# A change to a kernel

A Trainium2 kernel in raw Bass. Each change is traced through the code before it is run; then its result is given, and at the end why.

## The inputs

From the reference program:

~~~python
D_MODEL = 1024
BATCH = 1
SEQ = 512
DEPTH = 2
EPS = 1e-6
MLA_HEADS = 4
MLA_NOPE = 128
MLA_ROPE = 64
MLA_V = 128
MLA_Q_RANK = 384
MLA_KV_RANK = 256
MLA_ROPE_BASE = 10000.0
Q_BLOCK = 128
GLA_HEADS = 4
GLA_DK = 32
GLA_DV = 64
GLA_GATE_RANK = 16
GLA_GATE_NORM = 16.0
GLA_CHUNK = 64
RET_HEADS = 4
RET_DK = 32
RET_DV = 64
RET_CHUNK = 64
RET_ROPE_BASE = 10000.0
D_MIX = MLA_HEADS * MLA_V + GLA_HEADS * GLA_DV + RET_HEADS * RET_DV
IN_SIZES = (MLA_Q_RANK, MLA_KV_RANK, MLA_ROPE,
            GLA_HEADS * GLA_DK, GLA_HEADS * GLA_DK, GLA_HEADS * GLA_DV, GLA_GATE_RANK, GLA_HEADS * GLA_DV,
            RET_HEADS * RET_DK, RET_HEADS * RET_DK, RET_HEADS * RET_DV, RET_HEADS * RET_DV)
D_IN = sum(IN_SIZES)
D_FF = 2816
CONV_W = 3
DEPTH_2 = 1
HEAD_DIM = 64
BRANCH_WIDTH = D_MODEL // 2
A_GROUPS = ((128, 1), (512, 4), (2048, 16))
A_HEADS = BRANCH_WIDTH // HEAD_DIM
B_HEADS = BRANCH_WIDTH // HEAD_DIM
B_KV_HEADS = B_HEADS // 4
M_HEADS = 4
N_MEM = 256
def setup_inputs(seed=0):
    out = dict(first_inputs(seed))
    for name, value in second_inputs(seed + 1).items():
        if name != "x":
            out[name + "_2"] = value
    return out
def setup_inputs(seed=0):
    import zlib
    import numpy as np
    out = dict(_drawn_inputs(seed))
    spreads = {}
    factors = {'mla_q_norm': 3.836,
     'gla_b_gate': 8.0,
     'gla_out_norm': 7.28,
     'ret_out_norm': 7.267,
     'ffn_norm': 2.8,
     'ffn_conv_b': 3.773,
     'q_norm_2': 8.0,
     'k_norm_2': 8.0,
     'g_mem_2': 4.842}
    for name, (base, spread) in spreads.items():
        noise = np.random.default_rng([zlib.crc32(name.encode()), seed]).standard_normal(out[name].shape)
        drawn = base * np.exp(spread * noise) if base else spread * noise
        out[name] = __import__('jax').numpy.asarray(drawn.astype(out[name].dtype))
    for name, factor in factors.items():
        out[name] = (out[name] * factor).astype(out[name].dtype)
    return out
~~~

## The kernel

This version passes the check below. Parts that the changes do not touch are left out, as marked.

~~~python
import math
from collections import defaultdict
from contextlib import ExitStack
from functools import partial
import numpy as np
import concourse.bass as bass
from concourse import mybir
F32 = mybir.dt.float32
F32R = mybir.dt.float32r
BF16 = mybir.dt.bfloat16
U8 = mybir.dt.uint8
ALU = mybir.AluOpType
# ... lines 13 to 18 left out
KD = D // P
# ... lines 20 to 49 left out
CREDIT = {"w_split": 2, "tile_done": 1, "x_down": 1, "sq_sum": KD}
def constants():
# ... lines 52 to 61 left out
    sel = [np.zeros((P, P), f) for _ in range(2)]
# ... lines 63 to 104 left out
def build(nc, A, out, PER):
    ctx = ExitStack()
    sems = {}
    def sem(name):
        if name not in sems:
            sems[name] = ctx.enter_context(nc.semaphore(name))
        return sems[name]
    with ctx:
        def sb(name, shape, dt=F32):
            return ctx.enter_context(nc.sbuf_tensor(name, shape, dt))
        x_t = sb("x_t", [P, KD, S])
        w_raw = sb("w_raw", [P, 2, 2048])
        w_hi, w_lo = sb("w_hi", [P, 2, 2048], F32R), sb("w_lo", [P, 2, 2048], F32R)
# ... lines 118 to 181 left out
        gt_hi, gt_lo = at("gt_hi", 0, [P, 4, S], F32R), at("gt_lo", 8, [P, 4, S], F32R)
# ... lines 183 to 214 left out
        fulls2 = [at("full0", 90, [P, S])[:], at("full1", 94, [P, S])[:]]
# ... lines 216 to 221 left out
        def upto(eng, name, k=None):
            k = count[name] if k is None else k
            return layer[eng] * PER.get(name, 0) + CREDIT.get(name, 0) + k
        def tick(name, by=1):
            count[name] += by
            return by
# ... lines 228 to 231 left out
        def wsrc(name, l, c0, n, k0=0, k=None):
# ... lines 233 to 255 left out
        def two(name, c0, n=256, k0=0, k=None):
            return (k or A[name].shape[1] // P, [(0, wsrc(name, 0, c0, n, k0, k))])
        def second_chunks():
            out = []
            for hp in range(4):
                for gi in range(A_GROUPS):
                    c0 = (gi * A_HEADS + 2 * hp) * HD
                    out.append((KD, [(0, wsrc("w_in_2", 0, AQ + c0, P)), (P, wsrc("w_in_2", 0, AK + c0, P))]))
                if hp == 0:
# ... lines 265 to 267 left out
            def merge(br, b):
                for m in range(4):
                    out.append(two("w_in_2", MG + b * D + m * 256))
                    out.append(two(br, m * 256))
            out.extend(two("w_in_2", BQ + i * 256) for i in range(3))
            gate(GA)
            merge("w_br_a_2", 0)
# ... lines 275 to 277 left out
            merge("w_br_b_2", 1)
            gate(GM)
            merge("w_br_m_2", 2)
            out.extend(two("w_out_2", i * 256) for i in range(4))
            return out
        second = second_chunks()
        C2_V = 3
        C2_QK = 6
        C2_BQ = C2_QK + 12
        C2_GA = C2_BQ + 3
        C2_MA = C2_GA + 2
        C2_GB = C2_MA + 8
        C2_MQ = C2_GB + 2
        C2_KV = C2_MQ + 2
        C2_MB = C2_KV + 4
        C2_GM = C2_MB + 8
        C2_MM = C2_GM + 2
        C2_OUT = C2_MM + 8
        assert len(second) == C2_OUT + 4
        bank2 = [0 if C2_QK + 3 <= t // 2 < C2_GA else
                 (0, 3)[t % 2] if C2_GA <= t // 2 < C2_MQ or C2_MB <= t // 2 < C2_MM else t % 4
                 for t in range(2 * len(second))]
# ... lines 300 to 307 left out
        def mla_groups():
            groups = []
            for t in range(NT):
                insts = []
                for h in range(HEADS):
                    L, lo = (t + 1) * P, 64 * (h % 2)
                    q0 = t * P
                    score = [(0, L, qn[:, h, q0:q0 + P], kn[:, h, 0:L], True, False),
                             (0, L, qr[lo:lo + 64, h // 2, q0:q0 + P], kr[lo:lo + 64, 0:L], False, True)]
# ... lines 317 to 324 left out
        def a_pairs():
            pairs = []
            for hp in range(A_HEADS // 2):
                buf = qk[:, hp % 2]
                for r in range(RES):
                    own = slice(r * P, r * P + P)
                    score = [(0, S, lambda lo, b=buf, o=own: (b[lo:lo + 64, 0, o], b[lo:lo + 64, 1, :]))]
                    for gi in (1, 2):
                        score.append((S + (gi - 1) * P, P,
                                      lambda lo, b=buf, o=own, g=gi: (b[lo:lo + 64, 2 * g, o], b[lo:lo + 64, 2 * g + 1, o])))
                    pv = []
                    for e in range(2):
                        vcol = lambda gi: slice((gi * A_HEADS + 2 * hp + e) * HD, (gi * A_HEADS + 2 * hp + e + 1) * HD)
# ... lines 338 to 340 left out
        def b_pairs():
            pairs = []
            for hp in range(B_HEADS // 2):
                j = hp // 2
                for r in range(RES):
                    score = [(0, S, lambda lo, hp=hp, j=j, r=r: (q_b[lo:lo + 64, hp, r * P:r * P + P], k_b[lo:lo + 64, j, :]))]
# ... lines 347 to 351 left out
        def m_groups():
            groups = []
            for r in range(RES):
                insts = []
                for h in range(M_HEADS):
                    score = [(0, N_MEM, q_m[:, h, r * P:r * P + P], km[:, h, :], True, True)]
                    insts.append(Inst(N_MEM, score, None, [vm[:, c, h * P:h * P + P] for c in range(2)], h * P, P))
                groups.append((insts, o_br[:, r, :].rearrange("p (h d) -> p h d", h=M_HEADS)))
            return groups
# ... lines 361 to 372 left out
        def att_pe(pe, groups, probs, probs_t, fill={}, early={}, roped={}):
            base, obase = att_base["pe"], att_base["pe_o"]
            insts = [i for g_, _ in groups for i in g_]
# ... lines 376 to 393 left out
            def values(i):
# ... lines 395 to 398 left out
                for k, v in enumerate(it.pv):
# ... lines 400 to 405 left out
            for i in range(n):
# ... lines 407 to 413 left out
                if i in fill:
                    fill[i]()
# ... lines 416 to 418 left out
        def att_act(act, groups, pr, pt, fill={}):
            base = att_base["act"]
            insts = [i for g_, _ in groups for i in g_]
# ... lines 422 to 427 left out
            for i, it in enumerate(insts):
# ... lines 429 to 433 left out
                if i:
                    copy(i - 1)
                    if i - 1 in fill:
                        fill[i - 1]()
            copy(len(insts) - 1)
            if len(insts) - 1 in fill:
                fill[len(insts) - 1]()
            att_base["act"] += len(insts)
        def att_dve(dve, groups, fill={}, early={}):
            base, vbase = att_base["dve"], att_base["dve_pv"]
            insts = [i for g_, _ in groups for i in g_]
            banks = score_banks(insts)
            size = len(groups[0][0])
            def norm(q):
                dve.wait_ge(sem("pv"), upto(dve, "pv", vbase + (q + 1) * size))
                c = 16 + (q * size) % 16
                r = stats[:, 32:32 + size]
                dve.reciprocal(r, stats[:, c:c + size]).then_inc(sem("rinv"), tick("rinv"))
                dve.wait_ge(sem("rinv"), upto(dve, "rinv"))
                it = groups[q][0][0]
                src = ps[:, O_BANK, it.o_col:it.o_col + size * it.o_width].rearrange("p (h d) -> p h d", h=size)
                dve.tensor_tensor(groups[q][1], src, r.unsqueeze(2).to_broadcast([P, size, it.o_width]),
                                            ALU.mult).then_inc(sem("o_norm"), tick("o_norm"))
                dve.wait_ge(sem("o_norm"), upto(dve, "o_norm"))
            for i, it in enumerate(insts):
                dve.wait_ge(sem("score"), upto(dve, "score", base + i + 1))
                if it.mask is not None:
                    c0, table = it.mask
                    n = table.shape[-1]
                    part = wide_ps(banks[i % len(banks)], c0 + n)[:, c0:c0 + n]
                    dve.tensor_tensor(part, part, table, ALU.add).then_inc(sem("masked"), tick("masked"))
                    dve.wait_ge(sem("masked"), upto(dve, "masked"))
                if i - 2 in early:
                    early[i - 2]()
                c = i % 16
                dve.tensor_reduce(stats[:, c:c + 1], wide_ps(banks[i % len(banks)], it.width), AX.X, ALU.max,
                                            negate=True).then_inc(sem("nmax"), tick("nmax"))
                dve.wait_ge(sem("nmax"), upto(dve, "nmax"))
                if i - 2 in fill:
                    fill[i - 2]()
                if i % size == 1 and i > 1:
                    norm(i // size - 1)
            norm(len(groups) - 1)
            for i in (len(insts) - 2, len(insts) - 1):
                if i in fill:
                    fill[i]()
            att_base["dve"] += len(insts)
            att_base["dve_pv"] += len(insts)
        def pair_pe(pe, pairs, bank, ring, probs, probs_t, inv, fill={}, early=None, roped={}):
# ... lines 483 to 523 left out
            def slot(k):
                for f in fill.get(k, ()):
# ... lines 526 to 542 left out
        def pair_act(act, pairs, bank, pr, pt, norm, fill={}):
# ... lines 544 to 562 left out
            def slot(k):
                for f in fill.get(k, ()):
# ... lines 565 to 580 left out
        def pair_dve(dve, pairs, bank, inv, norm, fill={}):
            base, hbase = att_base["dve"], att_base["dve_pair"]
            def reduce(p, e):
                i, n = base + 2 * p + e, pairs[p].width
                c = (2 * p + e) % 16
                part = wide_ps(bank(p, e), n)
                dve.wait_ge(sem("score"), upto(dve, "score", i + 1))
                if pairs[p].mask is not None:
                    dve.tensor_tensor(part, part, pairs[p].mask, ALU.add).then_inc(sem("masked"), tick("masked"))
                    dve.wait_ge(sem("masked"), upto(dve, "masked"))
                dve.tensor_reduce(stats[:, c:c + 1], part, AX.X, ALU.max, negate=True).then_inc(sem("nmax"), tick("nmax"))
# ... lines 592 to 606 left out
            def slot(k):
                for f in fill.get(k, ()):
# ... lines 609 to 628 left out
        def norm_sq(act, tiles, buf):
            for k, t in enumerate(tiles):
                act.activation(buf[k], t, ACT.Square).then_inc(sem("sq"), tick("sq"))
                act.wait_ge(sem("sq"), upto(act, "sq"))
        def norm_stat(pe, first, tiles, bank, weights=None):
            for i, t in enumerate(tiles):
                pe.wait_ge(sem("sq"), upto(pe, "sq", first + i + 1))
                n = t.shape[-1]
                ins = pe.matmul(ps[:, bank, 0:n], weights if weights is not None else ones[:, :], t,
                                start=(i == 0), stop=(i == len(tiles) - 1))
            ins.then_inc(sem("stat"), tick("stat"))
        def sum_stat(pe, k):
            pe.wait_ge(sem("sq_sum"), upto(pe, "sq_sum", k))
            pe.matmul(ps[:, STAT_BANK, :], ones[:, :], rms_a[:], start=True, stop=True).then_inc(sem("stat"), tick("stat"))
        def norm_factor(act, first, bank, dim, dst):
            act.wait_ge(sem("stat"), upto(act, "stat", first + 1))
            n = dst.shape[-1]
            act.activation(dst, ps[:, bank, 0:n], ACT.Ln, bias=eps[:, 0:1], scale=1.0 / dim).then_inc(sem("log_ms"), tick("log_ms"))
            act.wait_ge(sem("log_ms"), upto(act, "log_ms"))
            act.activation(dst, dst, ACT.Exp, scale=-0.5).then_inc(sem("rms"), tick("rms"))
            act.wait_ge(sem("rms"), upto(act, "rms"))
        def parts_act(act, first, hi, fulls, start=0):
            for k, t in enumerate(hi, start):
# ... lines 652 to 658 stand in the diff
                dve.tensor_tensor(lo[k], fulls[k % 2], hi[k].bitcast(F32), ALU.subtract).then_inc(sem("h_lo"), tick("h_lo"))
                dve.wait_ge(sem("h_lo"), upto(dve, "h_lo"))
            for k in range(n):
# ... lines 662 to 667 stand in the diff
                if k == 0:
                    dve.wait_ge(sem("rms"), upto(dve, "rms", stat_no + 1))
                dve.scalar_tensor_tensor(dst, tiles[k], gain[:, k:k + 1], factor, ALU.mult, ALU.mult).then_inc(sem("h_full"), tick("h_full"))
                dve.wait_ge(sem("h_full"), upto(dve, "h_full"))
            return full
        def product(pe, dst, lhs, rhs, order, first=True, last=True, ready=None):
            for j, k in enumerate(order):
                (lh, ll), (rh, rl) = lhs(k), rhs(k)
                if ready is not None:
                    pe.wait_ge(sem("h_lo"), upto(pe, "h_lo", ready + j + 1))
                pe.matmul(dst, lh, rh, start=first and j == 0, stop=False)
                pe.matmul(dst, lh, rl, start=False, stop=False)
                ins = pe.matmul(dst, ll, rh, start=False, stop=last and j == len(order) - 1)
            return ins
        def features(pe, slot, half, K, hi, lo, bank, cols=P, n=S, k0=0, first=True, last=True, ready=None, order=None):
            wh, wl = slot_view(w_hi, slot, K), slot_view(w_lo, slot, K)
            c = slice(half * P, half * P + cols)
            return product(pe, ps[0:cols, bank, 0:n], lambda k: (wh[:, k, c], wl[:, k, c]),
                           lambda k: (hi[:, k0 + k, :], lo[:, k0 + k, :]), order or range(K), first, last, ready)
        def two_tiles(pe, slot, K, hi, lo, banks, widths, ready, order=None, before={}, turn=None):
            wh, wl = slot_view(w_hi, slot, K), slot_view(w_lo, slot, K)
            order = order or range(K)
            for j, k in enumerate(order):
# ... lines 691 to 693 left out
                for half in range(2):
                    c, dst = slice(half * P, half * P + widths[half]), ps[0:widths[half], banks[half], :]
                    last = j == len(order) - 1
                    pe.matmul(dst, wh[:, k, c], hi[:, k, :], start=j == 0, stop=False)
                    pe.matmul(dst, wh[:, k, c], lo[:, k, :], start=False, stop=False)
                    ins = pe.matmul(dst, wl[:, k, c], hi[:, k, :], start=False, stop=last)
                    if last:
                        ins.then_inc(sem("tile_done"), tick("tile_done"))
        def tokens(pe, slot, half, K, hi, lo, bank, tiles=(0, 1), c0=0, n=256, ready=None):
            wh, wl = slot_view(w_hi, slot, K), slot_view(w_lo, slot, K)
            for j, t in enumerate(tiles):
                ins = product(pe, ps[:, bank, j * n:j * n + n],
                              lambda k: (hi[:, k, t * P:t * P + P], lo[:, k, t * P:t * P + P]),
# ... lines 707 to 709 left out
        SLOT_A = [(0, 0, 1, 2, 2, 3, 4, 4, 5, 6, 6, 7), range(8, 20), range(20, 32),
                  (32, 33, 34, 35, 36, 37, 39, 40, 42, 43, 45, 46)]
        UNITS_B = [(k, part) for k in range(4, 16) for part in ((0, 1) if k % 4 < 2 else (None,))]
        SLOTS_B = sorted([3 * p + 1 for p in range(PAIRS - 1)] + [3 * p + 2 for p in (3, 7, 11)])
        SLOT_B = dict(zip(SLOTS_B, UNITS_B))
        def slots(*pairs_):
            out = defaultdict(list)
            for k, f in pairs_:
                out[k].append(f)
            return out
        FILL_M = {k: k for k in range(16)}
# ... lines 721 to 728 left out
        x1 = [qk[:, j // 6, j % 6] for j in range(KD)]
        fulls3 = [qk[:, 1, 2], qk[:, 1, 3]]
        heads16 = lambda t, d: t.rearrange("p t (h d) -> p (t h) d", d=d)
        SPLIT_K = [K for K, _ in layer_chunks(0)] + [KD, KD]
# ... lines 733 to 738 left out
        def _(sp):
# ... lines 740 to 748 left out
            def load(c, slot, parts, K):
                sp.wait_ge(sem("w_split"), upto(sp, "w_split", c - 1))
                for c0, src in parts:
                    n = src.shape[-1]
                    sp.dma_start(slot_view(w_raw, slot, K)[:, :, c0:c0 + n], src).then_inc(sem(f"w_loaded{slot}"), 16)
            with sp.Fori(0, DEPTH) as l:
                layer[sp] = l
                for c, (K, parts) in enumerate(layer_chunks(l)):
# ... lines 757 to 760 left out
                with sp.Fori(0, KF // 2) as i:
                    for s in range(2):
                        f = 2 * i + s
                        sp.wait_ge(sem("w_split"), upto(sp, "w_split", C_UP + f - 1))
                        for half in range(2):
                            src = A["ffn_w_up"][bass.ds(l, 1), :, bass.ds(f * P + half * FF, P)]
                            sp.dma_start(slot_view(w_raw, s, KD)[:, :, half * P:half * P + P],
                                         src.rearrange("a (k p) n -> p (a k) n", p=P)).then_inc(sem(f"w_loaded{s}"), 16)
                with sp.Fori(0, 2) as i:
                    for j in range(6):
                        m, kg = 2 * i + j // 3, j % 3
                        sp.wait_ge(sem("w_split"), upto(sp, "w_split", C_DOWN + 6 * i + j - 1))
                        K = DOWN_K[kg]
                        for k0 in (0, K // 2):
                            src = A["ffn_w_down"][bass.ds(l, 1), (8 * kg + k0) * P:(8 * kg + k0 + K // 2) * P, bass.ds(m * 256, 256)]
                            sp.dma_start(slot_view(w_raw, j % 2, K)[:, k0:k0 + K // 2, :],
# ... lines 777 to 779 left out
            def swap_halves(hp, j, t):
                n = 6 * hp + j
# ... lines 782 to 786 left out
                for b in range(4):
                    sp.dma_start(swapped[32 * b:32 * b + 32, (n + 2) % 4], qk[32 * (b ^ 1):32 * (b ^ 1) + 32, hp % 2, j]).then_inc(
                        sem(f"swapped{n % 4}"), 16)
            for c, (K, parts) in enumerate(second):
# ... lines 791 to 795 left out
                if c == C2_MA:
# ... lines 797 to 802 left out
                for hp in range(4):
                    first = C2_QK + 3 * hp if hp else 0
                    if first <= c - 2 < first + 3:
                        for j in (2 * (c - 2 - first), 2 * (c - 2 - first) + 1):
                            swap_halves(hp, j, 2 * first + j)
# ... lines 808 to 814 left out
        def _(pool):
            pool.memset(slot_view(w_raw, 0, KD)[:, :, P + ROPE + GATE_RANK:256], 0.0).then_inc(sem("w_split"), 1)
            pool.memset(ones[:], 1.0).then_inc(sem("w_split"), 1)
            pool.wait_ge(sem("w_split"), 2)
# ... lines 819 to 827 left out
            def split(c, slot, K):
                n = K * 256
                pool.wait_ge(sem("w_high"), upto(pool, "w_high", c + 1))
                pool.tensor_tensor(w_lo[:, slot, 0:n], w_raw[:, slot, 0:n], w_hi[:, slot, 0:n].bitcast(F32),
                                   ALU.subtract).then_inc(sem("w_split"), 1)
            layer[pool] = 0
            for c in range(2):
                split(c, c, KD)
            with pool.Fori(0, DEPTH) as l:
                layer[pool] = l
                for c in range(2, C_UP + 2):
                    if c == 2:
                        pool.wait_ge(sem("w_split"), upto(pool, "w_split", 2))
                    split(c, c % 2, SPLIT_K[c])
                    if c == C_OUT + 1:
                        pool.wait_ge(sem("ymla_rms"), upto(pool, "ymla_rms", 1))
                        ym = heads16(y_mla[:], VDIM)
                        pool.tensor_tensor(ym, ym, stats[:, 96:112].unsqueeze(2).to_broadcast([P, 16, VDIM]),
# ... lines 846 to 864 stand in the diff
                pe.wait_ge(sem("w_split"), upto(pe, "w_split", c + 1))
            def bank_free(t):
                if not isinstance(t, int) or t > 3:
                    pe.wait_ge(sem("tile_copied"), upto(pe, "tile_copied", t - 3))
            def tile(t, K, hi, lo, kind="f", width=P, **kw):
                c, half = t // 2, t % 2
                if half == 0:
                    split_ready(c)
                bank_free(t)
                if kind == "f":
                    ins = features(pe, c % 2, half, K, hi, lo, t % 4, width, **kw)
                else:
                    ins = tokens(pe, c % 2, half, K, hi, lo, t % 4, (2 * half, 2 * half + 1))
                ins.then_inc(sem("tile_done"), tick("tile_done"))
            pe.wait_ge(sem("init_i"), 16)
            pe.wait_ge(sem("init_x"), 16 * NT)
            pe.wait_ge(sem("w_split"), 2)
# ... lines 882 to 891 left out
            with pe.Fori(0, DEPTH) as l:
# ... lines 893 to 978 left out
                def ret_pairs(first):
                    if first == 0:
# ... lines 981 to 983 left out
                    pairs(lin[:, 2], lin[:, 3], RET_BANKS[first:first + 2], (first, first + 1))
# ... lines 985 to 1009 left out
                att_pe(pe, mla_groups(), prob, prob_t, fill={0: ret_halves, 2: partial(ret_pairs, 0), 4: partial(ret_pairs, 2), 7: ret_turn,
                                                            9: ret_update, 11: partial(ret_out, 0), 12: partial(ret_out, 1), 13: partial(turn_y, 0), 14: partial(turn_y, 1)})
# ... lines 1012 to 1027 left out
                with pe.Fori(0, 2) as i:
                    for q in range(2):
                        for part, K in enumerate(DOWN_K):
                            j = 3 * q + part
                            split_ready(C_DOWN + 6 * i + j)
                            pe.wait_ge(sem("hid_lo"), upto(pe, "hid_lo", 8 * part + K))
                            for half in range(2):
                                if part == 0:
                                    pe.wait_ge(sem("tile_copied"), upto(pe, "tile_copied", T_DOWN + 4 * i + 2 * q + half - 3))
                                features(pe, j % 2, half, K, hid_hi, hid_lo, 2 * q + half, k0=8 * part,
                                             first=part == 0, last=part == 2).then_inc(sem("tile_done"), tick("tile_done"))
# ... lines 1039 to 1044 left out
            def tile2(t, kind="f", K=KD, hi=h_hi, lo=h_lo, n=S, ready=None, part=None):
                c, half = t // 2, t % 2
                b = bank2[t]
                if part == 1:
                    features(pe, c % 2, half, K, hi, lo, b, first=False,
# ... lines 1050 to 1055 left out
                if part == 0:
                    features(pe, c % 2, half, K, hi, lo, b, last=False, order=range(K // 2))
                    return
                if kind == "f":
                    ins = features(pe, c % 2, half, K, hi, lo, b, n=n, ready=ready)
                elif kind == "t":
                    ins = tokens(pe, c % 2, half, K, hi, lo, b, (2 * half, 2 * half + 1), ready=ready)
                else:
                    ins = tokens(pe, c % 2, half, K, hi, lo, b, (half,))
# ... lines 1065 to 1068 left out
            def turn_branch(first):
# ... lines 1070 to 1073 left out
            def merge_tile(c0, k, first, part=None):
                if k % 4 == 2:
                    pe.wait_ge(sem("h_lo"), upto(pe, "h_lo", first + 4))
                if k % 4 < 2:
                    tile2(2 * c0 + k, part=part)
                else:
                    tile2(2 * c0 + k, K=4, hi=gt_hi, lo=gt_lo)
# ... lines 1081 to 1088 left out
            def next_tile(hp, j, part):
                t = 2 * (C2_QK + 3 * hp + 3) + j
                tile2(t, part=part)
            pair_pe(pe, a_pairs(), A_BANKS, 1, prob2, prob2_t, inv_a,
                    fill=slots(*[(SLOT_A[hp][2 * j + part], partial(next_tile, hp, j, part))
                                 for hp in range(4) for j in range(6) for part in range(2)]),
                    early=values_copied, roped={RES * hp: 6 * hp + 6 for hp in range(4)})
# ... lines 1096 to 1115 left out
            merge_tile(C2_MA, 0, 8)
# ... lines 1117 to 1120 left out
            merge_tile(C2_MA, 1, 8)
# ... lines 1122 to 1125 left out
            merge_tile(C2_MA, 2, 8)
            turn_b(4)
            merge_tile(C2_MA, 3, 8)
# ... lines 1129 to 1134 left out
            pair_pe(pe, b_pairs(), B_BANKS, 2, prob_b, prob_bt, inv_b,
                    fill=slots(*[(i, partial(merge_tile, C2_MA, k, 8, part)) for i, (k, part) in SLOT_B.items()]))
# ... lines 1137 to 1149 left out
            chunk2(C2_MQ)
            chunk2(C2_MQ + 1)
            pe.wait_ge(sem("h_lo"), upto(pe, "h_lo", 20))
            for j in range(4):
                chunk2(C2_KV + j, "f" if j < 2 else "m", hi=mem_hi, lo=mem_lo, n=N_MEM)
            pe.wait_ge(sem("tile_copied"), upto(pe, "tile_copied", 2 * C2_MB))
            pe.wait_ge(sem("h_lo"), upto(pe, "h_lo", 24))
            att_pe(pe, m_groups(), prob2, prob2_t,
                   fill={i: partial(merge_tile, C2_MB, k, 20) for i, k in FILL_M.items()})
# ... lines 1159 to 1162 left out
            for k in range(16):
                merge_tile(C2_MM, k, 24)
            split_ready(C2_OUT)
            for t in (2 * C2_OUT, 2 * C2_OUT + 1):
                pe.wait_ge(sem("tile_copied"), upto(pe, "tile_copied", before2[t] + 1))
            two_tiles(pe, C2_OUT % 2, KD, h_hi, h_lo, [bank2[2 * C2_OUT + i] for i in range(2)], (P, P), 28)
            for t in range(2 * C2_OUT + 2, 2 * C2_OUT + KD):
# ... lines 1170 to 1181 left out
        def _(act):
# ... lines 1183 to 1189 left out
            def high(c, slot, K, loaded):
                n = K * 256
                act.wait_ge(sem(f"w_loaded{slot}"), upto(act, f"w_loaded{slot}", 16 * loaded))
                act.activation(w_hi[:, slot, 0:n], w_raw[:, slot, 0:n], ACT.Copy).then_inc(sem("w_high"), 1)
            act.preload_act_table_set("natural_log_exp_and_others")
            for k in range(KD):
                act.wait_ge(sem("init_turn"), k + 1)
                act.activation(x_t[:, k], ps[:, MAIN + k % 4, :], ACT.Copy).then_inc(sem("init_xt"), 1)
# ... lines 1198 to 1200 left out
            for slot in range(2):
                act.wait_ge(sem(f"w_loaded{slot}"), 32)
                act.activation(w_hi[:, slot], w_raw[:, slot], ACT.Copy).then_inc(sem("w_high"), 1)
            dmas = [n_dma[0::2], n_dma[1::2]]
            Ks = [K for K, _ in layer_chunks(0)]
            def next_high(c):
                high(c + 2, c % 2, Ks[c + 2] if c + 2 < C_UP else KD, sum(dmas[c % 2][:c // 2 + 2]))
            with act.Fori(0, DEPTH) as l:
# ... lines 1209 to 1239 left out
                for t, d in enumerate(z_dst):
# ... lines 1241 to 1283 left out
                for j, d in enumerate([qn[:, h] for h in range(4)] + [qr[:, i] for i in range(2)]):
# ... lines 1285 to 1290 left out
                for j, d in enumerate([kn[:, h] for h in range(4)] +
# ... lines 1292 to 1303 left out
                att_act(act, mla_groups(), prob, prob_t, fill={
                    3: partial(lin_gate, LIN["ret"]["gate"], sig_r), 7: partial(lin_turned, 1, kd_t_r, 0),
                    11: partial(lin_copy, 1, o_sb_r, (0, 3), (0,)), 12: partial(lin_copy, 1, o_sb_r, (0, 3), (1,)),
                    13: partial(high_y, 0), 14: partial(high_y, 1)})
# ... lines 1308 to 1325 left out
                for k in range(KD):
                    act.wait_ge(sem("x_mix"), upto(act, "x_mix", k + 1))
                    act.activation(h_hi[:, k], x_t[:, k], ACT.Copy, scale=col(G_FFN + k, 1)).then_inc(sem("h_hi"), tick("h_hi"))
# ... lines 1329 to 1374 left out
            for k in range(KD):
                act.wait_ge(sem("x1_full"), upto(act, "x1_full", k + 1))
                act.activation(sq_2[:, k], x1[k], ACT.Square).then_inc(sem("sq"), tick("sq"))
# ... lines 1378 to 1380 left out
            def copy2(tile, dst, **kw):
                copy_tile(tile, bank2[tile], dst, **kw)
                c = tile // 2 + 2
                if tile % 2 and c < len(second):
                    slot, n = c % 2, second[c][0] * 128
                    loaded = sum(len(p_) for _, p_ in second[slot:c + 1:2])
                    act.wait_ge(sem(f"w_loaded{slot}"), upto(act, f"w_loaded{slot}", 16 * loaded))
                    for q in range(2):
                        act.activation(w_hi[:, slot, q * n:q * n + n], w_raw[:, slot, q * n:q * n + n],
                                       ACT.Copy).then_inc(sem("w_high"), 1)
# ... lines 1391 to 1398 left out
            def branch_parts(first):
                parts_act(act, first, [gt_hi[:, k] for k in range(4)], fulls2)
            def copy_qk(hp, j):
                copy2(2 * (C2_QK + 3 * hp if hp else 0) + j, qk[:, hp % 2, j], scale=HD ** -0.5 if j % 2 == 0 else 1.0)
            def copy_b(j):
                copy2(2 * C2_BQ + j, q_b[:, j] if j < 5 else v_feat[:])
            act.wait_ge(sem("x1"), upto(act, "x1", KD))
# ... lines 1406 to 1410 left out
            pair_act(act, a_pairs(), A_BANKS, prob2, prob2_t, norm_a,
                     fill=slots(*[(SLOT_A[hp][2 * j + 1], partial(copy_qk, hp + 1, j) if hp < 3 else partial(copy_b, j))
                                  for hp in range(4) for j in range(6)]))
# ... lines 1414 to 1421 left out
            parts_act(act, 8, [gt_hi[:, k] for k in (0, 1)], fulls2)
            copy2(2 * C2_GA + 2, sgates[0][:, 2], func=ACT.Silu)
            parts_act(act, 8, [gt_hi[:, 2]], fulls2, 2)
            copy2(2 * C2_GA + 3, sgates[0][:, 3], func=ACT.Silu)
            act.preload_act_table_set("natural_log_exp_and_others")
            parts_act(act, 8, [gt_hi[:, 3]], fulls2, 3)
# ... lines 1428 to 1432 left out
            for k in range(4):
                merge_copy(0, C2_MA, k)
            pair_act(act, b_pairs(), B_BANKS, prob_b, prob_bt, norm_bt,
                     fill=slots(*[(i, partial(merge_copy, 0, C2_MA, k)) for i, (k, part) in SLOT_B.items() if part != 0]))
# ... lines 1437 to 1452 left out
            parts_act(act, 12, [mem_hi[:, k] for k in range(KD)], [f[:, 0:N_MEM] for f in fulls2])
            for j in range(2):
                copy2(2 * C2_MQ + j, q_m[:, j], scale=P ** -0.5)
            branch_parts(20)
            for j in range(2, 4):
                copy2(2 * C2_MQ + j, q_m[:, j], scale=P ** -0.5)
            for j in range(4):
                copy2(2 * C2_KV + j, km[:, j], n=N_MEM)
            for j in range(4):
                copy2(2 * C2_KV + 4 + j, vm[:, j % 2, j // 2 * 256:j // 2 * 256 + 256], n=256)
            act.preload_act_table_set("exp_and_others")
            att_act(act, m_groups(), prob2, prob2_t, fill={i: partial(merge_copy, 1, C2_MB, k) for i, k in FILL_M.items()})
# ... lines 1465 to 1473 left out
            for k in range(16):
                merge_copy(2, C2_MM, k)
# ... lines 1476 to 1481 left out
            for k in range(KD):
                t = 2 * C2_OUT + k
# ... lines 1484 to 1495 left out
        def _(dve):
            dve.memset(eps[:], EPS).then_inc(sem("g_scaled"), 1)
            dve.wait_ge(sem("g_scaled"), 1)
            def add_square(x, scratch, first):
                if first:
# ... lines 1501 to 1506 left out
            for k in range(KD):
                dve.wait_ge(sem("init_xt"), k + 1)
                if k == 0:
                    dve.tensor_tensor(rms_a[:], x_t[:, k], x_t[:, k], ALU.mult).then_inc(sem("sq_sum"), 1)
                else:
                    dve.tensor_tensor(sq_in[:], x_t[:, k], x_t[:, k], ALU.mult).then_inc(sem("init_sq"), 1)
# ... lines 1513 to 1531 left out
            def split_low(c, slot, K):
                n = K * 256
                dve.wait_ge(sem("w_high"), upto(dve, "w_high", c + 1))
                dve.wait_ge(sem("w_split"), upto(dve, "w_split", c))
                dve.tensor_tensor(w_lo[:, slot, 0:n], w_raw[:, slot, 0:n], w_hi[:, slot, 0:n].bitcast(F32),
                                  ALU.subtract).then_inc(sem("w_split"), 1)
            with dve.Fori(0, DEPTH) as l:
# ... lines 1539 to 1544 left out
                hi, lo = [h_hi[:, k] for k in range(KD)], [h_lo[:, k] for k in range(KD)]
                xs = [x_t[:, k] for k in range(KD)]
                parts_dve(dve, 0, normed(dve, xs, col(G_ATTN, 8), rms_a[:], 0), hi, lo, fulls1)
# ... lines 1548 to 1558 left out
                dve.tensor_tensor(gl[:, 3], gl[:, 3], gl[:, 2], ALU.subtract).then_inc(sem("gate_log"), tick("gate_log"))
# ... lines 1560 to 1563 left out
                dve.tensor_tensor(by_tile(gl[:, 6]), b4[:, :, P - 1:P].to_broadcast([P, NT, P]), b4,
                                  ALU.subtract).then_inc(sem("decay_rest"), tick("decay_rest"))
                dve.wait_ge(sem("decay_rest"), upto(dve, "decay_rest"))
                def diff(i):
                    n = LEVELS[i]
                    v = gl[:, 0].rearrange("p (b n) -> p b n", n=2 * n)
                    dve.tensor_tensor(gl[:, 1].rearrange("p (b n) -> p b n", n=2 * n), v,
                                      v[:, :, n - 1:n].to_broadcast([P, S // (2 * n), 2 * n]),
                                      ALU.subtract).then_inc(sem("lvl_diff"), tick("lvl_diff"))
# ... lines 1573 to 1631 left out
                parts_dve(dve, PART["q"], normed(dve, [cq[:, k] for k in range(3)], col(G_Q, 3), rms_a[:], 1),
# ... lines 1633 to 1635 left out
                parts_dve(dve, PART["kv"], normed(dve, [cq[:, 3 + k] for k in range(2)], col(G_KV, 2), rms_b[:], 2),
                          hi[3:5], lo[3:5], fulls1)
# ... lines 1638 to 1645 left out
                def ret_decayed():
                    for j, (src, dec) in enumerate(((lin[:, 2], ret_q), (lin[:, 3], ret_k))):
# ... lines 1648 to 1650 left out
                def ret_weights(first):
                    dve.wait_ge(sem("lvl_a"), upto(dve, "lvl_a", 9 + first // 2))
                    for h in (first, first + 1):
# ... lines 1654 to 1664 left out
                def low(k, src, gain):
                    dve.scalar_tensor_tensor(lo[k], src, gain, hi[k].bitcast(F32), ALU.mult,
                                             ALU.subtract).then_inc(sem("h_lo"), tick("h_lo"))
# ... lines 1668 to 1671 left out
                att_dve(dve, mla_groups(), fill={
                    0: ret_rope, 1: ret_decayed, 2: partial(ret_weights, 0),
                    3: partial(lin_silu, 1, LIN["ret"]["gate"], sig_r),
                    4: lambda: (ret_weights(2), mla_squares(0)), 8: partial(mla_squares, 1),
                    9: partial(lin_update, 1, um_r, (3, 7), lambda t: ret_c),
                    12: partial(mla_squares, 2), 13: lambda: (lin_squares(1, o_sb_r, um_r), low_y(0), low_y(1))})
# ... lines 1678 to 1681 left out
                for m in range(KD):
                    dve.wait_ge(sem("tile_copied"), upto(dve, "tile_copied", 2 * C_OUT + m + 1))
                    dve.tensor_tensor(x_t[:, m], x_t[:, m], tmp[:, m % 2], ALU.add).then_inc(sem("x_mix"), tick("x_mix"))
                    dve.wait_ge(sem("x_mix"), upto(dve, "x_mix"))
                    add_square(x_t[:, m], tmp[:, m % 2], m == 0)
                for k in range(KD):
                    dve.wait_ge(sem("h_hi"), upto(dve, "h_hi", PART["ffn"] + k + 1))
                    low(k, x_t[:, k], col(G_FFN + k, 1))
                dve.memset(a_pad[:, :, 0:2], 0.0).then_inc(sem("pad"), tick("pad"))
                with dve.Fori(0, KF // 2) as i:
                    for s in range(2):
# ... lines 1693 to 1714 left out
                        dve.tensor_tensor(hid_lo[:, bass.ds(f, 1), :].rearrange("p a n -> p (a n)"), b_sb[:],
                                                       hid_hi[:, bass.ds(f, 1), :].rearrange("p a n -> p (a n)").bitcast(F32),
                                                       ALU.subtract).then_inc(sem("hid_lo"), 1)
# ... lines 1718 to 1721 left out
                with dve.Fori(0, 2) as i:
                    for q in range(2):
                        for part in range(2):
                            split_low(C_DOWN + 6 * i + 3 * q + part + 2, (3 * q + part) % 2, DOWN_K[(part + 2) % 3])
                        for half in range(2):
# ... lines 1727 to 1729 left out
                            x_m = x_t[:, bass.ds(4 * i + j, 1), :].rearrange("p a n -> p (a n)")
# ... lines 1731 to 1735 left out
                                dve.wait_ge(sem("sq_reset"), upto(dve, "sq_reset", 1))
                            dve.tensor_tensor(rms_a[:], rms_a[:], src, ALU.add).then_inc(sem("sq_sum"), 1)
                            dve.wait_ge(sem("sq_sum"), upto(dve, "sq_sum", KD + 4 * i + j + 1))
                        split_low(C_DOWN + 6 * i + 3 * q + 4, (3 * q + 2) % 2, DOWN_K[1])
                count["x_down"] = KD
                count["sq_tile"], count["sq_sum"] = 2 * KD - 1, 2 * KD
            end_layer("dve")
            layer[dve] = 2
            att_base.update(dve=0, dve_pv=0)
            by_class = lambda t: t.rearrange("p (n r) -> p r n", r=RES)
            for k in range(KD):
                if k == 0:
                    dve.wait_ge(sem("rms"), upto(dve, "rms", 1))
                dve.scalar_tensor_tensor(x1[k].rearrange("p (r n) -> p r n", r=RES), by_class(x_t[:, k]),
# ... lines 1750 to 1755 stand in the diff
                    if b < 2:
                        src = o_br[:, k, :]
                    else:
                        dve.wait_ge(sem("o_turned"), upto(dve, "o_turned", k + 1))
# ... lines 1760 to 1766 stand in the diff
                dst = merged[:, n]
                term = dst if b == 0 else tmp2[:]
                ins = dve.scalar_tensor_tensor(term, gate_br[:, half], 1.0, y_br[:, half], ALU.add, ALU.mult)
                if b:
                    ins.then_inc(sem("merge_term"), tick("merge_term"))
                    dve.wait_ge(sem("merge_term"), upto(dve, "merge_term"))
# ... lines 1773 to 1778 stand in the diff
            def rope_qk(hp, j):
                z, n = qk[:, hp % 2, j], 6 * hp + j
                dve.wait_ge(sem("tile_copied"), upto(dve, "tile_copied", 2 * (C2_QK + 3 * hp if hp else 0) + j + 1))
                dve.wait_ge(sem(f"swapped{n % 4}"), 64 * (n // 4 + 1))
                dve.tensor_tensor(tmp2[:], swapped[:, (n + 2) % 4], a_sin[:], ALU.mult).then_inc(sem("rope_sin"), tick("rope_sin"))
                dve.wait_ge(sem("rope_sin"), upto(dve, "rope_sin"))
                dve.tensor_tensor(z, z, a_cos[:], ALU.mult).then_inc(sem("rope_cos"), tick("rope_cos"))
                dve.wait_ge(sem("rope_cos"), upto(dve, "rope_cos"))
                dve.tensor_tensor(z, z, tmp2[:], ALU.add).then_inc(sem("roped"), tick("roped"))
# ... lines 1788 to 1795 stand in the diff
            def norm_b(j):
                dve.wait_ge(sem("rms"), upto(dve, "rms", 2 + j + 1))
                z = q_b[:, j]
                dve.scalar_tensor_tensor(z, z, g2[:, 56 + j // 4:57 + j // 4], rms_a[:], ALU.mult,
                                         ALU.mult).then_inc(sem("h_norm"), tick("h_norm"))
                dve.wait_ge(sem("h_norm"), upto(dve, "h_norm"))
            def rope_b(j):
                rope(j, q_b[:, j], ps[:, 6 + j % 2, :], ax_cos, ax_sin, q_b[:, j], tmp2[:])
            norm_b(0)
            norm_b(1)
            rope_b(0)
            rope_b(1)
            norm_b(2)
            norm_b(3)
            norm_b(4)
            rope_b(2)
            rope_b(3)
            rope_b(4)
            dve.wait_ge(sem("k_spread"), upto(dve, "k_spread", 1))
# ... lines 1815 to 1842 stand in the diff
            dve.wait_ge(sem("rms"), upto(dve, "rms", 9))
            dve.wait_ge(sem("x1"), upto(dve, "x1", KD))
            for r in range(RES):
                c = slice(r * P, r * P + P)
                dve.tensor_tensor(out_t[:, :, c], out_t[:, :, c], rms_a[:, c].unsqueeze(1).to_broadcast([P, KD, P]),
                                  ALU.mult).then_inc(sem("out_scaled"), tick("out_scaled"))
                dve.wait_ge(sem("out_scaled"), upto(dve, "out_scaled"))
                dve.tensor_tensor(out_t[:, :, c], out_t[:, :, c], x_t[:, :, c], ALU.add).then_inc(sem("out_full"), tick("out_full"))
                dve.wait_ge(sem("out_full"), upto(dve, "out_full"))
            end_layer("dve")
        return total
PER_LAYER = {
    "tab_loaded": 16, "ymla": 1, "stat": 4, "tile_done": 2 * CH_LAYER, "gate": 1, "lvl_a": 10, "kd_turned": 2,
    "u_sum": 2, "o_lin": 4, "rot": 5, "score": 16, "pt_done": 16, "pv": 16, "y_turned": 8, "log_ms": 4, "rms": 4,
    "h_hi": 29, "tile_copied": TILES_LAYER, "gk": 1, "gate_abs": 1, "gate_exp": 1, "gate_ln": 1, "decay_exp": 2,
# ... lines 1858 to 1864 left out
    "conv": KF, "silu_scaled": KF, "hid_lo": KF, "sq_reset": 1, "x_down": 8, "w_split": CH_LAYER,
    "w_high": CH_LAYER, "w_loaded0": 16 * 49, "w_loaded1": 16 * 51,
# ... lines 1867 to 1871 left out
def kernel(**inputs):
# ... lines 1873 to 1879 left out
    aps = {n: nc.dram_tensor(f"in_{n}_dram", a.shape, _mybir.dt.from_np(a.dtype), kind="ExternalInput").ap()
           for n, a in arrays.items()}
    out = nc.dram_tensor("out_0_dram", (1, S, D), _mybir.dt.float32, kind="ExternalOutput").ap()
    build(nc, aps, out, PER_LAYER)
    r = _run(nc, [{f"in_{n}_dram": a for n, a in arrays.items()}], core_ids=[0])
    return r.results[0]["out_0_dram"]
~~~

## The check

Each version is built for the chip and then run in the instruction-level simulator with its race detector on. The run must end, and the outputs must be finite and agree with the reference within bounds. A version can fail by a data race, a semaphore race, a deadlock, NaN or inf, wrong values, a read of memory that it has not written, or a refusal by the build. The simulator fills memory that was never written with NaN and refuses most reads of bytes that still belong to an earlier tile.

## Change 1, to the kernel above

~~~diff
--- before.py
+++ after.py
@@ -652,7 +652,7 @@
                 act.wait_ge(sem("h_full"), upto(act, "h_full", first + k + 1))
                 act.activation(t, fulls[k % 2], ACT.Copy).then_inc(sem("h_hi"), tick("h_hi"))
                 act.wait_ge(sem("h_hi"), upto(act, "h_hi"))
-        def parts_dve(dve, first, full, hi, lo, fulls):
+        def parts_dve(dve, first, full, hi, lo, fulls, after={}):
             n = len(lo)
             def low(k):
                 dve.wait_ge(sem("h_hi"), upto(dve, "h_hi", first + k + 1))
@@ -662,6 +662,8 @@
                 full(k, fulls[k % 2])
                 if k:
                     low(k - 1)
+                if k in after:
+                    after[k]()
             low(n - 1)
         def normed(dve, tiles, gain, factor, stat_no):
             def full(k, dst):
@@ -846,19 +848,9 @@
                                            ALU.mult).then_inc(sem("ymla"), tick("ymla"))
                         pool.wait_ge(sem("ymla"), upto(pool, "ymla"))
             layer[pool] = 2
-            pool.wait_ge(sem("w_split"), upto(pool, "w_split", 2))
-            for c, (K, _) in enumerate(second):
-                if c > 1:
-                    slot, n = c % 2, K * 128
-                    for q in range(2):
-                        pool.wait_ge(sem("w_high"), upto(pool, "w_high", 2 * c - 1 + q))
-                        ins = pool.tensor_tensor(w_lo[:, slot, q * n:q * n + n], w_raw[:, slot, q * n:q * n + n],
-                                                 w_hi[:, slot, q * n:q * n + n].bitcast(F32), ALU.subtract)
-                    ins.then_inc(sem("w_split"), 1)
-                if c == 1:
-                    for k in range(KD):
-                        pool.wait_ge(sem("x1_full"), upto(pool, "x1_full", k + 1))
-                        pool.tensor_copy(x_t[:, k], x1[k]).then_inc(sem("x1"), tick("x1"))
+            for k in range(KD):
+                pool.wait_ge(sem("x1_full"), upto(pool, "x1_full", k + 1))
+                pool.tensor_copy(x_t[:, k], x1[k]).then_inc(sem("x1"), tick("x1"))
         @block.tensor
         def _(pe):
             def split_ready(c):
@@ -1750,6 +1742,14 @@
                                                    g2[:, k:k + 1], by_class(rms_a[:]), ALU.mult, ALU.mult).then_inc(sem("x1_full"), tick("x1_full"))
                 dve.wait_ge(sem("x1_full"), upto(dve, "x1_full"))
             parts_dve(dve, 0, normed(dve, x1, g2[:, 8:16], rms_a[:], 1), hi, lo, fulls3)
+            def split2(c):
+                slot, n = c % 2, second[c][0] * 128
+                dve.wait_ge(sem("w_split"), upto(dve, "w_split", c))
+                for q in range(2):
+                    dve.wait_ge(sem("w_high"), upto(dve, "w_high", 2 * c - 1 + q))
+                    ins = dve.tensor_tensor(w_lo[:, slot, q * n:q * n + n], w_raw[:, slot, q * n:q * n + n],
+                                            w_hi[:, slot, q * n:q * n + n].bitcast(F32), ALU.subtract)
+                ins.then_inc(sem("w_split"), 1)
             def branch_parts(b, c0, first):
                 def gated(k, dst):
                     dve.wait_ge(sem("tile_copied"), upto(dve, "tile_copied", 2 * c0 + k + 1))
@@ -1760,7 +1760,10 @@
                         src = ps[:, 4 + k, :]
                     dve.tensor_tensor(dst, src, sgates[b][:, k], ALU.mult).then_inc(sem("h_full"), tick("h_full"))
                     dve.wait_ge(sem("h_full"), upto(dve, "h_full"))
-                parts_dve(dve, first, gated, [gt_hi[:, k] for k in range(4)], [gt_lo[:, k] for k in range(4)], fulls2)
+                parts_dve(dve, first, gated, [gt_hi[:, k] for k in range(4)], [gt_lo[:, k] for k in range(4)], fulls2,
+                          after={1: partial(split2, c0 + 2)} if b != 1 else {})
+                if b != 1:
+                    split2(c0 + 3)
             def merge(b, c0, k):
                 half, n = k % 2, 2 * (k // 4) + k % 2
                 dve.wait_ge(sem("tile_copied"), upto(dve, "tile_copied", 2 * c0 + k + 1))
@@ -1773,6 +1776,7 @@
                     ins = dve.tensor_tensor(dst, dst, tmp2[:], ALU.add)
                 ins.then_inc(sem("merged"), tick("merged"))
                 dve.wait_ge(sem("merged"), upto(dve, "merged"))
+            split2(2)
             dve.wait_ge(sem("win_loaded"), 48)
             dve.tensor_copy(win[:], win_in[:]).then_inc(sem("win_cast"), 1)
             dve.wait_ge(sem("win_cast"), 1)
@@ -1788,8 +1792,14 @@
                 dve.wait_ge(sem("roped"), upto(dve, "roped"))
             for j in range(6):
                 rope_qk(0, j)
+                if j == 1 or j == 3:
+                    split2(3 + j // 2)
+            for c in range(5, C2_QK + 3 + 2):
+                split2(c)
             pair_dve(dve, a_pairs(), A_BANKS, inv_a, norm_a,
-                     fill=slots(*[(SLOT_A[hp][2 * j + 1] + 2, partial(rope_qk, hp + 1, j)) for hp in range(3) for j in range(6)]))
+                     fill=slots(*[(SLOT_A[hp][2 * j + 1] + 2, partial(rope_qk, hp + 1, j)) for hp in range(3) for j in range(6)],
+                                *[(SLOT_A[hp][2 * j + 1] + 1, partial(split2, C2_QK + 3 * hp + 3 + j // 2 + 2))
+                                  for hp in range(4) for j in (1, 3, 5)]))
             branch_parts(0, C2_GA, 8)
             dve.wait_ge(sem("late_loaded"), 16)
             ax_cos, ax_sin = late[:, 3 * P:3 * P + S], late[:, 3 * P + S:3 * P + 2 * S]
@@ -1815,28 +1825,49 @@
             for j in range(2):
                 dve.tensor_copy(k_b[:, j], ps[:, 4 + j, :]).then_inc(sem("k_b"), tick("k_b"))
                 dve.wait_ge(sem("k_b"), upto(dve, "k_b"))
+            split2(C2_MA + 2)
             for k in (2, 3):
                 merge(0, C2_MA, k)
+            split2(C2_MA + 3)
             pair_dve(dve, b_pairs(), B_BANKS, inv_b, norm_bt,
-                     fill=slots(*[(i, partial(merge, 0, C2_MA, k)) for i, (k, part) in SLOT_B.items() if k % 4 > 1]))
+                     fill=slots(*[(i, partial(merge, 0, C2_MA, k)) for i, (k, part) in SLOT_B.items() if k % 4 > 1],
+                                *[(i, partial(split2, C2_MA + k // 2 + 2)) for i, (k, part) in SLOT_B.items() if k % 2 and part != 0]))
+            split2(C2_MQ)
+            split2(C2_MQ + 1)
             parts_dve(dve, 12, normed(dve, [mem_t[:, k] for k in range(KD)], g2[:, 16:24], rms_a[:, 0:N_MEM], 7),
                       [mem_hi[:, k] for k in range(KD)], [mem_lo[:, k] for k in range(KD)], [f[:, 0:N_MEM] for f in fulls2])
+            split2(C2_KV)
+            split2(C2_KV + 1)
             branch_parts(1, C2_GB, 20)
-            att_dve(dve, m_groups(), fill={i: partial(merge, 1, C2_MB, k) for i, k in FILL_M.items() if k % 4 > 1})
+            for c in range(C2_KV + 2, C2_MB + 2):
+                split2(c)
+            def merge_m(k):
+                if k % 4 > 1:
+                    merge(1, C2_MB, k)
+                if k % 2:
+                    split2(C2_MB + k // 2 + 2)
+            att_dve(dve, m_groups(), fill={i: partial(merge_m, k) for i, k in FILL_M.items()})
             branch_parts(2, C2_GM, 24)
             def merged_low(k):
                 dve.wait_ge(sem("h_hi"), upto(dve, "h_hi", 28 + k + 1))
                 dve.tensor_tensor(h_lo[:, k], merged[:, k], h_hi[:, k].bitcast(F32), ALU.subtract).then_inc(sem("h_lo"), tick("h_lo"))
                 dve.wait_ge(sem("h_lo"), upto(dve, "h_lo"))
-            for k in (2, 3, 6, 7, 10, 11):
-                merge(2, C2_MM, k)
+            for k in range(12):
+                if k % 4 > 1:
+                    merge(2, C2_MM, k)
+                if k % 2:
+                    split2(C2_MM + k // 2 + 2)
+            split2(C2_OUT)
             for m in range(KD - 2):
                 merged_low(m)
             for k in (14, 15):
                 merge(2, C2_MM, k)
+            split2(C2_OUT + 1)
             for m in range(KD - 2, KD):
                 merged_low(m)
             for k in range(1, KD):
+                if k in (2, 4):
+                    split2(C2_OUT + 1 + k // 2)
                 dve.wait_ge(sem("sq"), upto(dve, "sq", 21 + k + 1))
                 dve.tensor_tensor(rms_a[:], sq_2[:, 0] if k == 1 else rms_a[:], sq_2[:, k], ALU.add).then_inc(sem("sq_sum"), tick("sq_sum"))
                 dve.wait_ge(sem("sq_sum"), upto(dve, "sq_sum"))
~~~

### Trace

**Step 1. Hunks in diff order.**
- `parts_dve` gains `after={}`, a hook run after `low(k - 1)`.
- Pool loses the second-phase split loop (`w_lo`, waits on `w_high`, increments of `w_split`) and one wait on `w_split`. It keeps the `x1` copies into `x_t`.
- New `split2(c)` on the Vector engine: waits `w_split` at c and `w_high` at 2c-1 and 2c, writes `w_lo[:, c % 2]`, and increments `w_split`.
- `branch_parts` for b 0 and 2 calls `split2(c0 + 2)` after k=1 and `split2(c0 + 3)` at the end.
- `split2(2)` is placed before the `win` cast. Splits 3 and 4 sit inside the rope loop, and 5 to 10 follow it.
- `pair_dve` for A gets splits at slot +1. The `pair_dve` for B gets splits at the same slot as the copy.
- `split2(C2_MQ)`, `split2(C2_MQ + 1)`, `split2(C2_KV)` and `split2(C2_KV + 1)` surround the memory `parts_dve`. The rest go around the `merge` loop for k 2 and 3, `branch_parts(1, ...)`, the M attention and the tail.

**Step 2. Chunk numbers and coverage.**
C2_QK=6, BQ=18, GA=21, MA=23, GB=31, MQ=33, KV=35, MB=39, GM=47, MM=49, OUT=57, so 61 chunks.
The calls run:
- 2; 3, 4; 5..10
- A fill: 8 + 3hp + 3 + j//2, giving 11..22
- 23, 24; 25, 26
- B fill: 27..32
- 33, 34; 35, 36; 37..40
- `merge_m`: 41..48
- 49, 50; 51..56; 57; 58; 59; 60

Each chunk from 2 to 60 appears once and in order. (The A base is C2_QK + 3 + 2 = 11 directly; the "8 + 3" above is the same value.) The wait `upto(dve, "w_split", c)` therefore always finds its predecessor on the same queue, if every slot runs.

**Step 3. Operands and removed waits.**
`w_lo`, `w_raw` and `w_hi` lie in SBUF, and `split_low` already subtracts the same three on this engine, so the operands are legal.
Could `w_lo` be overwritten under a matmul? `w_high` for chunk c is issued inside `copy2` of the odd tile of chunk c-2, after that tile was copied, so PE has finished that slot.
Pool's removed `w_split` wait guarded splits that are gone. Its `x_t[:, k]` write still follows `x1_full`, which the reader of `x_t[:, k]` increments on completion. That suspicion closes on `pool.wait_ge(sem("x1_full"), ...)`.

**Step 4. The counter of `w_high`.**
Chunks 0 and 1 account for 2, and each later chunk adds 2. After chunk c the count is 2 + 2(c-1) = 2c. `split2(c)` asks for 2c-1 and 2c, so the arithmetic is exact. It also means `split2(c)` cannot pass until Scalar has executed `copy2(2(c-2)+1)`.

**Step 5. First trips.**
`split2(2)` needs copy of tile 1. Its operands need `h_lo` 8, given by `parts_dve(0)` before it.
`split2(3)` after rope j=1 needs tile 3, and `split2(4)` after j=3 needs tile 5 from chunk 2, already split. Ropes 4 and 5 need swaps issued at c=4, whose load needs chunk 2 split. These run forward.
Splits 5..10 need the copies of chunks 3..8. The Scalar lines for those are left out, but tile order puts them ahead of `pair_act`, whose first copy is tile 18.

**Step 6. A fill.**
Split 11 is at slot 3 and its copy at Scalar slot 2. PE first uses chunk 11 at slot 5.
Middle: split 14 is at slot 12, used at 16.
Last: split 22 is at slot 46+1 = 47. Does the Vector queue run slot 47? With 16 pairs and three slots each, 47 is the last index; the deciding lines of `pair_dve` are left out, so nothing is charged here.

**Step 7. `branch_parts(0, 21, 8)`.**
`split2(23)` needs the copy of tile 43, on which `gated(1)` already waited; the `w_high` issue follows that copy at once.
`split2(24)` needs tile 45, copied by Scalar after `parts_act(act, 8, [gt_hi[:, 2]], fulls2, 2)`, which needs `h_full` 11. The Vector queue has issued 12 by then. No cycle shows in the printed lines; the SP block at `c == C2_MA` is left out.

**Step 8. B fill.**
The splits sit at slots 10, 13, 23, 28, 37, 43, with chunk 27 made at 10 and used at 16, and chunk 30 made at 28 and used at 40. A Vector wait for a copy of the same slot already exists for `merge` at slots 11 and 13, so both kinds of slot carry such a wait.

**Step 9. After B: chunks 33 to 36.**
Vector order: `split2(33)`, `split2(34)`, `parts_dve(dve, 12, ...)`, `split2(C2_KV)` = 35, `split2(C2_KV + 1)` = 36, then `branch_parts(1, C2_GB, 20)`.
Scalar order, printed without a gap:
- `parts_act(act, 12, ...)`
- `copy2(2 * C2_MQ + j, ...)` for j = 0, 1, tiles 66 and 67
- `branch_parts(20)`
- `copy2` for j = 2, 3, tiles 68 and 69

Splits 33 and 34 need tiles 63 and 65, gate tiles copied before tile 66. Split 35 needs tile 67, copied right after `parts_act(act, 12, ...)`; the Vector queue has supplied `h_full` 13..20. It passes, and `w_high` stands at 70.

Split 36 waits for `w_high` 71. Which call issues it? `c = tile // 2 + 2` equals 36 for chunk 34, odd tile 69, so it is the j=3 copy, behind Scalar's `branch_parts(20)`.

**Step 10. Does Scalar's `branch_parts(20)` need the blocked queue?**
It calls `parts_act(act, 20, gt_hi...)`, whose first act is `act.wait_ge(sem("h_full"), upto(act, "h_full", first + k + 1))`, that is 21. `h_full` has been raised by 8 + 4 + 8 = 20 in this phase. The 21st is issued by `gated(0)` in the Vector queue's `branch_parts(1, C2_GB, 20)`, which stands after `split2(36)`.
Vector waits at 71 for Scalar; Scalar waits at `h_full` 21 for Vector. `norm_b` raises `h_norm`, not `h_full`, and nothing else raises `w_high`. The Trainium skill's architecture page describes each engine as having its own instruction stream, meeting the others only through semaphores, so neither blocked queue can step past its wait. Before the change Pool held the wait for chunk 36, so Vector could reach `gated(0)`.

**Step 11. Remaining places.**
37..40 follow `branch_parts(1)` and need chunks 35..38, whose copies come after Scalar's `branch_parts(20)`; they would be well placed. `merge_m` pairs each split with an odd copy of its slot. In the tail, 57 needs chunk 55, 58 needs chunk 56, and 59 and 60 need output tiles. None of this is reached.

**Step 12. Weighing.**
The A-phase slot 47 and the SP block stay unseen. The cycle at chunk 36 rests wholly on printed lines and holds on every schedule. The forecast is that the run stops with Vector in `split2(36)` and Scalar in `parts_act` for `gt_hi[:, 0]`, with PE and the rest starving behind them.

Verdict before the run: it deadlocks (chance of passing: 3 in 100).

### Result

The version deadlocked.

~~~text
DeadlockException: Deadlock detected!
simulate(): machine quiescent with 9 timeline(s) still parked — deadlock:
  Core 0: ACT waits for DVE, DVE waits for ACT.
  The program has branches, so an instruction said to be still to come may never run.
  Core 0: ACT is stuck at I-9813 (Activation, kernel.py:653): h_full (Sem179) is 46 and must be >= 47. DVE I-12318 (TensorTensor, kernel.py:1761) would add 1, but comes 2 instructions after I-12314, where DVE is stuck; 7 more instructions would add to it.
  Core 0: DVE is stuck at I-12314 (TensorTensor, kernel.py:1750): w_high (Sem126) is 178 and must be >= 179. ACT I-9831 (Activation, kernel.py:1381) would add 1, but comes 12 instructions after I-9813, where ACT is stuck; 49 more instructions would add to it.
  Core 0: PE is stuck at I-6403 (EventSemaphore, just before kernel.py:680): w_split (Sem104) is 146 and must be >= 147. DVE I-12316 (TensorTensor, kernel.py:1750) would add 1, but comes 1 instruction after I-12314, where DVE is stuck; 24 more instructions would add to it.
  Core 0: SP is stuck at I-786 (DMACopy, kernel.py:755): w_split (Sem104) is 146 and must be >= 147. DVE I-12316 (TensorTensor, kernel.py:1750) would add 1, but comes 1 instruction after I-12314, where DVE is stuck; 24 more instructions would add to it.
  Core 0: PL is stuck at I-12714 (Even
~~~

## Trying a fix

Steps 9 and 10 hold: `w_high` 179 is 108 plus `split2(36)`'s 71, and `h_full` 47 is 26 plus 21, which `gated(0)` supplies. The misplaced line is `split2(C2_KV + 1)`; it must follow `branch_parts(1, C2_GB, 20)`. The message breaks off at PL.

~~~diff
--- before.py
+++ after.py
@@ -1838,7 +1838,6 @@
                       [mem_hi[:, k] for k in range(KD)], [mem_lo[:, k] for k in range(KD)], [f[:, 0:N_MEM] for f in fulls2])
             split2(C2_KV)
-            split2(C2_KV + 1)
             branch_parts(1, C2_GB, 20)
-            for c in range(C2_KV + 2, C2_MB + 2):
+            for c in range(C2_KV + 1, C2_MB + 2):
                 split2(c)
             def merge_m(k):
~~~

Vector now gives `h_full` 21 to 24 before it waits for `w_high` 71, so Scalar can reach tile 69. The loop takes chunks 36 to 40 in order, and their copies precede `att_act`. The `merge_m` splits follow Scalar's copies by a slot, and the tail splits wait only for earlier copies. The risk left is a second fault in the stretches the first run never reached, where some Scalar and PE lines are left out. Chance of passing: 88 in 100.

The patched version passed the check.

The run confirms that this one move ends the cycle and that the later splits complete; the patched version was not run on a chip. The patch cures the fault and keeps every second-phase split on Vector. It gives up little: Scalar reaches tile 69 only after `h_full` 24, so chunk 36's split could at best have stood after `gated(3)`, with only `low(2)` and `low(3)` left to follow it. The forecast's "wait only for earlier copies" is false: `split2` also waits for `w_split` at c, which its predecessor on the same queue supplies.

## Why change 1 failed

The rule that decides the case is that an in-order queue cannot pass its own unmet wait; the Trainium skill's page on debugging hangs lists unsatisfiable semaphore waits as a cause. Before the change Pool's separate queue held the waits of the second-phase splits, which left Vector free to supply what Scalar needed. A chip would hang too; that is not run.

The trace in hindsight. The forecast of the trace was right. Steps 9 and 10 decided it, and they hold.

Step 6's slot 47 and Step 7's `c == C2_MA` block rested on left-out lines, as did the claim in Step 9 that the gate tiles are copied before tile 66. The message shows the splits before chunk 36 done, and the patched version, which keeps every other split in place, completes. The tail placements that Step 11 judged sound are settled by the same pass, in the simulator only.

To carry over. When semaphore waits move from one engine's queue onto another, find for each moved wait the instruction that increments it, list what that engine waits for before it, follow those signals back through any further engine, and check that none of them depends on an instruction that comes later on the queue that received the wait.
